# A change to a kernel

A Trainium2 kernel in raw Bass. Each change is traced through the code before it is run; then its result is given, and at the end why.

## The inputs

From the reference program:

~~~python
D_MODEL = 1024
BATCH = 1
SEQ = 256
DEPTH = 1
GRID_W = 64
D_MIX = D_MODEL
HEAD_DIM = 64
N_Q_HEADS = 8
N_KV_HEADS = 2
GQA_GROUP = N_Q_HEADS // N_KV_HEADS
ATTN_W = N_Q_HEADS * HEAD_DIM
KV_W = N_KV_HEADS * HEAD_DIM
LRU_W = D_MIX - ATTN_W
LRU_BLOCKS = 8
LRU_BW = LRU_W // LRU_BLOCKS
LRU_C = 8.0
CONV_W = 4
CONV_PAD_L = 2
ROPE_THETA = 10000.0
ROPE_HALF = HEAD_DIM // 2
Q_BLOCK = 128
N_EXPERTS = 32
TOP_K = 4
D_FF = D_MODEL
SWIGLU_ALPHA = 1.702
SWIGLU_LIMIT = 7.0
MOE_BLOCK = 256
NORM_EPS = 1e-5
IN_W = ATTN_W + 2 * KV_W + 2 * LRU_W
DEPTH_2 = 2
MEM_LEN = 256
N_EVEN = (DEPTH_2 + 1) // 2
N_ODD = DEPTH_2 // 2
EPS = 1e-6
A_HEADS = 4
A_WIDTH = D_MODEL // 2
HEAD_DIM_2 = A_WIDTH // A_HEADS
IDX_HEADS = 16
IDX_DIM = 64
TOPK_MAX = 256
ROPE_THETA_2 = 500000.0
POOL_WINDOWS = (2, 4, 8, 16)
B_WIDTH = D_MODEL - A_WIDTH
POOL_GROUP = B_WIDTH // len(POOL_WINDOWS)
AB_SIZES = (A_WIDTH, A_WIDTH, A_WIDTH, B_WIDTH, IDX_HEADS * IDX_DIM, IDX_HEADS, IDX_DIM)
C_HEADS = 4
def setup_inputs(seed=0):
    out = dict(first_inputs(seed))
    for name, value in second_inputs(seed + 1).items():
        if name != "x":
            out[name + "_2"] = value
    return out
def setup_inputs(seed=0):
    import zlib
    import numpy as np
    out = dict(_drawn_inputs(seed))
    spreads = {}
    factors = {'b_gate': 7.039,
     'b_up': 8.0,
     'b_down': 6.932,
     'norm_cross_2': 8.0,
     'norm_mem_2': 5.876,
     'a_q_norm_2': 8.0,
     'a_k_norm_2': 8.0,
     'conv_b_in_2': 5.544,
     'conv_dw_b_2': 3.117,
     'conv_ln_b_2': 6.406,
     'cross_q_norm_2': 8.0,
     'cross_k_norm_2': 8.0}
    for name, (base, spread) in spreads.items():
        noise = np.random.default_rng([zlib.crc32(name.encode()), seed]).standard_normal(out[name].shape)
        drawn = base * np.exp(spread * noise) if base else spread * noise
        out[name] = __import__('jax').numpy.asarray(drawn.astype(out[name].dtype))
    for name, factor in factors.items():
        out[name] = (out[name] * factor).astype(out[name].dtype)
    return out
~~~

## The kernel

This version passes the check below. Parts that the changes do not touch are left out, as marked.

~~~python
from contextlib import ExitStack
import numpy as np
import concourse.bass as bass
from concourse import mybir
F32 = mybir.dt.float32
I32 = mybir.dt.int32
ALU = mybir.AluOpType
ACT = mybir.ActivationFunctionType
AX = mybir.AxisListType.X
P = 128
T = 256
D = 1024
C = D // P
UNIT = 2048
RING = 12
E = 32
NARROW = 64
WIDE = 128
BLOCKS = T // WIDE
# ... lines 20 to 24 left out
IDX = 64
# ... lines 26 to 35 left out
AT = {}
N_UNITS = 0
for _name, _n in PLAN:
    AT[_name] = N_UNITS
# ... lines 40 to 69 left out
TABLES = [("cos1", T), ("sin1", T), ("cos2", T), ("sin2", T), ("cos3", T), ("sin3", T), ("rot1", P),
          ("ident", P), ("ones", P), ("heads", P), ("before", P), ("iota", T),
# ... lines 72 to 77 left out
RES = {1: 0, 3: 1, 4: 2, 5: 3, 6: 4, 7: 5}
STATS = (0, 2, 3, 5, 7, 9, 11, 13)
DEVS = (0, 2, 4, 8, 10, 12, 14, 16)
SCALED = {0: 0, 2: 1, 3: 2, 4: 3, 5: 4, 6: 5, 7: 6}
# ... lines 82 to 87 stand in the diff
LINKED = JOBS + 12
OUTPUTS = ("co0", "conv_out", "co1")
W_AT, Q_AT, T_AT = {}, {}, {}
_w = _q = _t = 0
# ... lines 92 to 98 left out
class Chain:
    def __init__(self, eng, sem, offset=0):
        self.eng, self.sem, self.offset, self.n = eng, sem, offset, 0
    def mark(self, ins):
        ins.then_inc(self.sem, 1)
        self.n += 1
    def settle(self):
        self.eng.wait_ge(self.sem, self.offset + self.n)
    def link(self, ins):
        self.mark(ins)
        self.settle()
def build(nc, x, mem, stream, vecs, tables, moe_b, b_down, w_router, b_router, mem_kv, out):
    with ExitStack() as ctx:
# ... lines 112 to 116 left out
        xT = sb("xT", [P, C, T])
        xn = sb("xn", [P, C, T])
        xg = sb("xg", [P, C, T])
# ... lines 120 to 145 left out
        flag = sb("flag", [P, 1], I32)
        load = sb("load", [P, E], I32)
        PS = [ctx.enter_context(nc.psum_tensor(f"bank{i}", [P, 512], F32)) for i in range(8)]
        def V(name, i=0, n=1):
            return vec[:, VAT[name] + i:VAT[name] + i + n]
        def tb(name):
            return tab[:, TAT[name]:TAT[name] + dict(TABLES)[name]]
# ... lines 153 to 160 left out
        def two(bank):
            return PS[bank][:, :].rearrange("p (a t) -> p a t", a=2)
        def over(ap, n):
            return ap.unsqueeze(1).broadcast_to((P, n, ap.shape[-1]))
        def along(ap, n):
            return ap.unsqueeze(2).broadcast_to((ap.shape[0], ap.shape[1], n))
# ... lines 167 to 188 left out
        yS = reg(6656, D)
        G = reg(7680, 2, E + 1)
# ... lines 191 to 195 left out
        exr = reg(8080, 2, E)
        gs = reg(8144, 4)
        cnt = reg(8150, 2)
        GT = reg(8192, T)
        bd = reg(8448, 2 * P)
        sel = reg(9472, 2, WIDE)
        selg = reg(9728, 2, WIDE)
        selgT = reg(9984, T)
# ... lines 204 to 296 left out
        S = {n: sem(n) for n in names}
        moe_sem_names = """sel_ready selg_ready selT_mm selT_ready xa_mm xgt_ready xs_mm xs_ready y_mm y_ready
            y_zero y_half wscat_mm chain chain2
            g_mm g_ready u_mm u_ready tg_mm tu_mm sig_in sig_ready h_ready""".split()
        M = {n: sem(f"moe_{n}") for n in moe_sem_names}
# ... lines 302 to 309 left out
        def _(sp):
            def load_table(first, last, done):
                lo, hi = TAT[first], TAT[last] + dict(TABLES)[last]
                sp.dma_start(tab[:, lo:hi], tables[:, lo:hi]).then_inc(done, 16)
            sp.dma_start(vec[:, 0:C], vecs[:, 0:C]).then_inc(S["x_loaded"], 16)
            for p in range(4):
                sp.dma_start(xT[:, 2 * p:2 * p + 2, :], x[:, 2 * p:2 * p + 2, :]).then_inc(piece_sem(p), 16)
                sp.dma_start(ring[:, 0, 512 * p:512 * (p + 1)], stream[0][:, 512 * p:512 * (p + 1)])\
                    .then_inc(piece_sem(p), 16)
            for u in range(HELD):
                if u == 2:
                    sp.dma_start(ring[:, HELD, :], mem).then_inc(S["mem_loaded"], 16)
# ... lines 322 to 325 left out
                if u:
                    sp.dma_start(ring[:, u, :], stream[u]).then_inc(landed[u], 16)
                else:
                    sp.dma_start(vec[:, C:NV], vecs[:, C:NV]).then_inc(S["vec_loaded"], 16)
                    load_table("ident", "ones", S["vec_loaded"])
            for dst, src in ((wr, w_router), (br, b_router), (mbias, moe_b)):
                sp.dma_start(dst[:], src).then_inc(S["router_loaded"], 16)
            load_table("cos2", "sin3", S["router_loaded"])
            load_table("before", "rcount", S["router_loaded"])
            def keep(e, j):
                u = AT["moe"] + 12 * e + j
                n = UNIT // len(kept[j])
                for i, part in enumerate(kept[j]):
                    sp.dma_start(part, stream[u][:, n * i:n * (i + 1)]).then_inc(S["kept_loaded"], 16)
            for u in range(HELD, EARLY + RING):
                if slot_of(u) == HELD:
                    sp.wait_ge(S["mixed_ready"], 4)
                    for j in (8, 9, 7):
                        keep(KEPT[0], j)
                    sp.wait_ge(S["o_mm"], 8)
                    sp.wait_ge(S["ksum_mm"], 4)
                    for j in (10, 11):
                        keep(KEPT[0], j)
                    sp.wait_ge(S["k_spilled"], 16)
                    sp.wait_ge(S["v_spilled"], 16)
                    sp.wait_ge(S["units_done"], EARLY)
                elif slot_of(u) < HELD:
                    sp.wait_ge(S["units_done"], u - HELD + 1)
                sp.dma_start(ring[:, slot_of(u), :], stream[u]).then_inc(landed[slot_of(u)], 16)
            turns = (N_UNITS - EARLY) // RING
            def load_slot(i, s):
                sp.wait_ge(S["units_done"], i * RING + (EARLY + s - RING + 1))
                sp.dma_start(ring[:, s, :], stream[i * RING + (EARLY + s)]).then_inc(landed[s], 16)
            def mark_slot(i, s):
                sp.wait_ge(S["units_done"], i * RING + (EARLY + s - RING + 1))
                sp.dma_start(ring[0:16, s, 0:16], stream[i * RING + (EARLY + s)][0:16, 0:16])\
                    .then_inc(landed[s], 16)
            for s in range(RING):
                if s == MOE_AT:
                    sp.wait_ge(S["sq_ready"], 8)
                    sp.wait_ge(S["xg_ready"], 2 * C)
                    sp.wait_ge(S["tok_mm"], 5)
                    keep(KEPT[0], 6)
                load_slot(1, s)
            def turns_of(first, last):
                with sp.Fori(first, last) as i:
                    for s in range(RING):
                        load_slot(i, s)
            def turns_kept(e):
# ... lines 375 to 380 left out
            sp.wait_ge(S["units_done"], AT["moe"] + 12 * (KEPT[0] + 1))
            for n, j in enumerate(KEPT_UNITS):
# ... lines 383 to 388 left out
            for u in range(EARLY + turns * RING, N_UNITS):
                sp.wait_ge(S["units_done"], u - RING + 1)
                sp.dma_start(ring[:, slot_of(u), :], stream[u]).then_inc(landed[slot_of(u)], 16)
            for j in range(4):
                sp.wait_ge(S["res_ready"], 4 * 6 + j + 1)
                sp.dma_start(out[:, 2 * j:2 * j + 2, :], xT[:, 2 * j:2 * j + 2, :]).then_inc(S["out_stored"], 16)
            sp.wait_ge(S["out_stored"], 64)
        @block.gpsimd
        def _(pool):
# ... lines 398 to 403 left out
            pool.dma_start(mem_kv[2].rearrange("p (a t) -> p a t", a=8), xg[:, :, :]).then_inc(S["mem_back"], 16)
# ... lines 405 to 407 left out
            pool.dma_start(bd[:, :], b_down).then_inc(S["bd_loaded"], 16)
            pool.memset(G[:, :, E:E + 1], 0.0).then_inc(S["pads_ready"], 1)
# ... lines 410 to 412 left out
            pool.memset(yS[:, 0:256], 0.0).then_inc(M["y_zero"], 1)
            pool.memset(yS[:, 256:512], 0.0).then_inc(M["y_ready"], 1)
            pool.memset(selgT, 0.0).then_inc(M["selT_ready"], 1)
            pool.wait_ge(S["xmoe_ready"], 4)
# ... lines 417 to 420 left out
            def swap_index(i, dst, src):
                pool.wait_ge(S["irot_in"], 64 * i)
                for g in (0, 8, 64, 72):
                    h = g ^ 8
                    pool.dma_start(dst[g:g + 8], src[h:h + 8]).then_inc(S["irot_in"], 16)
# ... lines 426 to 450 left out
            pool.dma_start(xg[:, :, :], mem_kv[2].rearrange("p (a t) -> p a t", a=8)).then_inc(S["mem_back"], 16)
        @block.tensor
        def _(pe):
            def tile(u, t, n=P):
# ... lines 455 to 470 stand in the diff
            def normed(n):
                return S["xn_ready"], 4 * SCALED[n], 2
            def stat(n):
                pe.wait_ge(S["ssum_ready"], n + 1)
                for b in range(2):
                    for c in range(2):
                        mm = pe.matmul(PS[stat_bank(n)][:, b:b + 1], sq[:, c, b * P:(b + 1) * P], tb("ones")[:, 0:1],
                                       start=(c == 0), stop=(c == 1))
                if n == 2:
                    pe.wait_ge(S["unsum_ready"], 1)
                    for b in range(2):
                        mm = pe.matmul(PS[stat_bank(n)][:, 2 + b:3 + b], un[:, 0, b * P:(b + 1) * P],
                                       tb("ones")[:, 0:1], start=True, stop=True)
                mm.then_inc(S["stat_mm"], 1)
            def spread(n):
                pe.wait_ge(S["std_ready"], DEVS[n] + (4 if n == 2 else 2))
                for bank, src in ((4, nst), (7, nst2)) if n == 2 else ((stat_bank(n), nst),):
                    for b in range(2):
                        mm = pe.matmul(PS[bank][:, b * P:(b + 1) * P], src[:, b:b + 1].broadcast_to((P, P)),
                                       tb("ident"), start=True, stop=True)
                mm.then_inc(S["stat_mm"], 1)
            def first_unit(n, u, dst):
                stationary(u, dst, xg, gained(n), {(0, 7): lambda: stat(n), (1, 4): lambda: spread(n)})
            def products(ws, u, kn, x, sums, regions, names, opens=False, closes=False):
# ... lines 495 to 498 left out
                for p in names:
                    a, b = use[p]
                    for k in range(kn):
                        lhs = ws[a][:, k * P:(k + 1) * P] if isinstance(a, int) else tile(u, at[a] + k)
                        mm = pe.matmul(regions[p], lhs, b[:, k, :], start=opens and p == names[0] and k == 0,
                                       stop=closes and p == names[-1] and k == kn - 1, skip_group_check=True)
# ... lines 505 to 536 left out
            def part_linear(u, bank, rhs, ks, opens, ready, ms=(0, 1)):
                if opens:
                    await_unit(u)
                for m in ms:
                    for k in ks:
                        if m == 0 and ready:
                            pe.wait_ge(ready[0], ready[1] + k)
# ... lines 544 to 595 left out
            pe.matmul(PS[7][:, 0:T], tb("ones"), kst[0][:, 0, :], start=True, stop=True).then_inc(S["mstat_mm"], 1)
# ... lines 597 to 695 left out
            def paired_scores(p):
# ... lines 697 to 700 left out
                for b in range(2):
                    for h in range(2):
                        rows = slice(64 * h, 64 * (h + 1))
# ... lines 704 to 707 left out
            def paired_outputs(p):
# ... lines 709 to 711 left out
                for kb in range(2):
                    for h in range(2):
                        rows = slice(64 * h, 64 * (h + 1))
# ... lines 715 to 749 left out
            def router(chunks):
                for k in chunks:
                    pe.wait_ge(S["xg_ready"], C + k + 1)
                    r = slice(E * (k % 4), E * (k % 4 + 1))
                    mm = pe.matmul(PS[5][r, T:2 * T], wr[:, k, :], xg[:, k, :], start=(k < 4), stop=(k >= 4),
                                   skip_group_check=True)
                return mm
            def logits_major():
                pe.wait_ge(S["lg_ready"], 1)
                for tk in range(2):
                    mm = pe.transpose(PS[5][:, tk * P:(tk + 1) * P], quart[:, tk * P:(tk + 1) * P], tb("ident"))
                mm.then_inc(S["rout_mm"], 1)
            def tokens_major(g):
                bank = PS[6 + g % 2]
                if g >= 2:
                    pe.wait_ge(S["tok_ready"], g - 1)
                for c in range(4):
                    mm = pe.transpose(bank[:, c * P:(c + 1) * P],
                                      xg[:, 4 * (g % 2) + c, (g // 2) * P:(g // 2 + 1) * P], tb("ident"))
                mm.then_inc(S["tok_mm"], 1)
            def preload(chunks):
                for c in chunks:
                    pe.matmul(PS[c // 2][:, (c % 2) * T:(c % 2 + 1) * T], tb("ident"), xT[:, c, :],
                              start=(c % 2 == 0), stop=False, skip_group_check=True)
            pe.wait_ge(S["router_loaded"], 80)
            router((0, 1, 2, 3, 4, 5))
            preload((0, 1))
# ... lines 777 to 781 left out
            preload((2, 3, 4, 5))
            pe.wait_ge(S["mask_ready"], 1)
            cp = PS[5][:, 64:64 + 3 * E].rearrange("p (a e) -> p a e", a=3)
            pe.matmul(cp[:, 0, :], tb("before"), msk[:, 0, :], start=True, stop=True)
            for g, w in ((1, "before"), (2, "ones")):
                pe.matmul(cp[:, g, :], tb("ones"), msk[:, 0, :], start=True, stop=False)
                mm = pe.matmul(cp[:, g, :], tb(w), msk[:, 1, :], start=False, stop=True)
# ... lines 789 to 808 stand in the diff
                    mm = pe.transpose(bank[:, tk * P:(tk + 1) * P], selg[:, tk, :], tb("ident"))
                    if frees and tk == 0:
                        mm.then_inc(S["units_done"], 1)
                mm.then_inc(M["selT_mm"], 1)
            def pick_tokens(n, w):
                pe.wait_ge(M["sel_ready"], n + 1)
                for tk in range(2):
                    for h in range(2):
                        at = 512 * (h ^ w)
                        mm = pe.matmul(PS[4][NARROW * h:NARROW * (h + 1), :],
                                       sel[:, tk, NARROW * h:NARROW * (h + 1)], xtok[:, tk, at:at + 512],
                                       start=(tk == 0), stop=(tk == 1))
                mm.then_inc(M["xa_mm"], 1)
            def turn_tokens(n, w):
                pe.wait_ge(M["xgt_ready"], nth(n, w))
                for c in range(4):
                    mm = pe.transpose(PS[5][:, c * P:(c + 1) * P], xgt[:, c * P:(c + 1) * P], tb("ident"))
                mm.then_inc(M["xs_mm"], 1)
            def scatter_halves(n, part):
                if part == 0:
                    pe.wait_ge(M["y_zero"], n + 1)
                for c in ((0, 4, 1, 5), (2, 6, 3, 7))[part]:
                    rows = slice(NARROW * (c // 4), NARROW * (c // 4 + 1))
# ... lines 832 to 837 stand in the diff
                if isinstance(e, int) and j in kept:
                    at = D * kk + 512 * h
                    part = UNIT // len(kept[j])
                    return kept[j][at // part][:, at % part:at % part + 512]
                return ring[:, expert_slot(j), D * kk + 512 * h:D * kk + 512 * (h + 1)]
            def turn_wide(n, w, kind):
# ... lines 844 to 848 left out
                for c in range(4):
                    mm = pe.transpose(PS[4 + (w ^ kind)][:, c * P:(c + 1) * P],
                                      (gA, uA)[kind][w][:, c * P:(c + 1) * P], tb("ident"))
                mm.then_inc(M[("tg_mm", "tu_mm")[kind]], 1)
            def turn(n, w, kind):
# ... lines 854 to 857 left out
                for c in range(4):
                    mm = pe.transpose(PS[6 + kind][:, c * P:(c + 1) * P],
                                      (gA, uA)[kind][w][:, c * P:(c + 1) * P], tb("ident"))
                mm.then_inc(M[("tg_mm", "tu_mm")[kind]], 1)
            def narrow_pass(n, e):
                for name in ("xa_mm", "xs_mm"):
# ... lines 864 to 900 left out
            def wide_pass(n, e, frees):
# ... lines 902 to 960 left out
                turn_tokens(n + 1, 0)
                pe.wait_ge(M["selT_ready"], n + 2)
                for c in range(C):
# ... lines 964 to 967 left out
                    mm = pe.matmul(PS[c // 2][:, (c % 2) * T:(c % 2 + 1) * T], yS[:, c * P:(c + 1) * P],
                                   selgT[:, :], start=False, stop=False, skip_group_check=True)
                    if frees and c == 0:
                        mm.then_inc(S["units_done"], 1)
                mm.then_inc(M["wscat_mm"], 1)
# ... lines 973 to 980 stand in the diff
                pe.nop()
            def kept_expert(e):
                here = pe.bass.cur_bb
                pe.wait_ge(M["xs_ready"], nth(e, 0))
                pe.br_cond(tokens_of(e) < NARROW + 1, f"pe_narrow{e}", f"pe_wide{e}")
# ... lines 986 to 990 left out
            def expert_in_blocks(e):
                for b in range(BLOCKS):
                    pe.wait_ge(M["xs_ready"], nth(e * BLOCKS + b, 0))
                    wide_pass(e * BLOCKS + b, e, b == BLOCKS - 1)
            def experts(one, kept_one):
                slots = {pe.engine: LOOP_SLOT}
                places = []
                for n, (first, last) in enumerate(((0, KEPT[0]), (KEPT[0] + 1, KEPT[1]), (KEPT[1] + 1, E))):
                    with pe.bass.Fori(first, last, engines=[pe.engine], head_slot=slots) as e:
                        one(e)
                    if n < 2:
# ... lines 1002 to 1028 stand in the diff
            for k in range(C):
                pe.wait_ge(S["xn_ready"], 4 * SCALED[2] + k // 2 + 1)
                pe.matmul(PS[5][:, 0:T], tile(u, k), xn[:, k, :], start=(k == 0), stop=(k == C - 1))
            for b in range(2):
# ... lines 1033 to 1037 left out
            stationary(AT["iqb"], two(2), xn)
            stationary(AT["iqb"] + 1, two(3), xn)
            def index_scores(p):
# ... lines 1041 to 1043 left out
                for b in range(2):
                    keys = (b + 1) * P
                    for h in (2 * p, 2 * p + 1):
                        rows = slice(IDX * (h % 2), IDX * (h % 2 + 1))
                        mm = pe.matmul(two(INDEX_BANKS[h % 4])[:, b, 0:keys], iqr[rows, p, b * P:(b + 1) * P],
                                       ikn[rows, 0:keys], start=True, stop=True)
                        if b:
                            mm.then_inc(S["iscore_mm"], 1)
            for j in range(4):
# ... lines 1053 to 1056 left out
                stationary((AT["dk"] + j), two(2 + j % 2), xn)
# ... lines 1058 to 1238 left out
            def taps():
                c = ON_PE[0]
                pe.wait_ge(S["hp_ready"], c + 1)
                for t in range(TAPS):
                    pe.wait_ge(S["diag_ready"], t + 1)
                    for h in range(2):
                        mm = pe.matmul(PS[4 + t % 2][halves[(h + t) % 2], 0:T], diag[halves[h], t % NDIAG, :],
                                       hp[halves[h], c, t:t + T], start=(t < 2), stop=(t == TAPS - 2),
                                       skip_group_check=True)
# ... lines 1248 to 1270 left out
            for i, c in enumerate((0, 1, 2, 3) + ON_PE + (4, 5, 6)):
                if c in ON_PE:
                    pe.wait_ge(S["hc_pe"], ON_PE.index(c) + 1)
                else:
                    pe.wait_ge(S["hc_dve"], c + 1)
                mm = pe.matmul(PS[0][:, 0:T], tb("ones"), hc[:, c, :], start=(i == 0), stop=(i == C - 1))
# ... lines 1277 to 1280 left out
            pe.matmul(PS[1][:, 0:T], tb("ones"), sq[:, 0, :], start=True, stop=True).then_inc(S["lnsum_mm"], 1)
# ... lines 1282 to 1290 left out
            assert AT["ffn1"] + 3 * NG + 1 == N_UNITS
            pe.br("pe_done")
            for e, here in kept_from:
                pe.bass.switch_bb(f"pe_wide{e}", parent=here)
# ... lines 1295 to 1306 stand in the diff
        def _(act):
            chain = Chain(act, S["act_chain"])
            def f(out_, in_, fn, **kw):
                return act.activation(out_, in_, fn, **kw)
            def squares(n, j):
# ... lines 1312 to 1318 stand in the diff
            def deviation(n, eps):
                if n == 0:
                    act.wait_ge(S["vec_loaded"], 32)
                act.wait_ge(S["stat_mm"], STATS[n] + 1)
                f(nst[:, :], PS[stat_bank(n)][:, 0:2], ACT.Sqrt, scale=1.0 / D, bias=V(eps)).then_inc(S["std_ready"], 1)
            def copy_spread(n):
                act.wait_ge(S["stat_mm"], STATS[n] + 2)
                f(rb[:, :], PS[7 if n == 2 else stat_bank(n)][:, 0:T], ACT.Copy).then_inc(S["rb_ready"], 1)
# ... lines 1327 to 1331 left out
            def norm_behind(name, n):
                for j in range(4):
                    if j:
# ... lines 1335 to 1338 left out
                        f(out_part[:, 0:2, :], PS[OUT_BANKS[j][0]][:, 0:2 * P].rearrange("p (a t) -> p a t", a=2),
                          ACT.Copy).then_inc(S["quad_copied"], 1)
# ... lines 1341 to 1345 left out
            def heads(first, count, scale, src, evacuate, fill=None, fill_sum=None, copied=None):
# ... lines 1347 to 1360 left out
                for a in range(first, first + count):
# ... lines 1362 to 1366 left out
                    f(pT[:, a % 2, :, :], two(6 + a % 2), ACT.Copy).then_inc(S["pT_ready"], 1)
# ... lines 1368 to 1403 left out
            for j in range(2):
                act.wait_ge(S["units_done"], AT["lru_gate"] + j + 1)
                f(lgate[:, 2 * j:2 * j + 2, :], two(j), ACT.Copy).then_inc(S["lgate_ready"], 1)
# ... lines 1407 to 1473 left out
            for a in range(8):
# ... lines 1475 to 1478 left out
                f(pT[:, a % 2, :, :], two(6 + a % 2), ACT.Copy).then_inc(S["pT_ready"], 1)
# ... lines 1480 to 1482 left out
                if a % 2:
                    act.wait_ge(S["o_mm"], a + 1)
                    f(at1[:, a // 2, :], two(4)[:, 0, :], ACT.Copy).then_inc(S["o_ready"], 2)
# ... lines 1486 to 1491 left out
            f(quart, PS[5][:, T:2 * T], ACT.Copy).then_inc(S["lg_ready"], 1)
            deviation(1, "eps5")
            f(small[:, 24:25], V("eps6"), ACT.Exp)
            act.wait_ge(S["lg_ready"], 3)
            for tk in range(2):
                last = f(exr[:, tk, :], lg[:, tk, 0:E], ACT.Exp, bias=gs[:, tk:tk + 1])
            last.then_inc(S["gex_ready"], 1)
            act.wait_ge(S["std_ready"], DEVS[1] + 2)
            for g in range(4):
                act.wait_ge(S["tok_mm"], g + 1)
                f(xtok[:, g // 2, 512 * (g % 2):512 * (g % 2) + 512], PS[6 + g % 2][:, :], ACT.Identity,
# ... lines 1503 to 1511 stand in the diff
                f(xgt, PS[4][:, :], ACT.Copy).then_inc(M["xgt_ready"], 1)
            def copy_xs(n):
                act.wait_ge(M["xs_mm"], nth(n, 0))
                f(xs[:, :, :], PS[5][:, :].rearrange("p (c n) -> p c n", c=4), ACT.Copy).then_inc(M["xs_ready"], 1)
            def widen_xs(n):
                act.wait_ge(M["xs_ready"], nth(n, 0))
                f(xw[:, 0:4, 0:NARROW], xs[:, :, 0:NARROW], ACT.Copy)
                f(xw[:, 4:8, NARROW:WIDE], xs[:, :, NARROW:WIDE], ACT.Copy)
                act.wait_ge(M["xs_mm"], nth(n, 1))
                pb = PS[5][:, :].rearrange("p (c n) -> p c n", c=4)
                f(xw[:, 4:8, 0:NARROW], pb[:, :, 0:NARROW], ACT.Copy)
                f(xw[:, 0:4, NARROW:WIDE], pb[:, :, NARROW:WIDE], ACT.Copy).then_inc(M["xs_ready"], 1)
            def selected(n, bank):
                act.wait_ge(M["selT_mm"], n + 1)
                f(selgT, bank[:, 0:T], ACT.Copy).then_inc(M["selT_ready"], 1)
            def halves(n):
                for kind in range(2):
                    name, dst = (("g", gA), ("u", uA))[kind]
                    act.wait_ge(M[f"{name}_mm"], nth(n, 0))
                    f(dst[0], PS[4 + kind][:, :], ACT.Copy).then_inc(M[f"{name}_ready"], 1)
                act.wait_ge(M["sig_in"], nth(n, 0))
                f(sg, ge[0], ACT.Sigmoid, scale=1.702).then_inc(M["sig_ready"], 1)
            def wide_halves(n):
                for w in range(2):
                    act.wait_ge(M["g_mm"], nth(n, w))
                    f(gA[w], PS[4 + w][:, :], ACT.Copy).then_inc(M["g_ready"], 1)
# ... lines 1538 to 1541 left out
                f(uA[0], PS[6][:, :], ACT.Copy).then_inc(M["u_ready"], 1)
                copy_picked(n + 1, 0)
                act.wait_ge(M["u_mm"], nth(n, 1))
                f(uA[1], PS[7][:, :], ACT.Copy).then_inc(M["u_ready"], 1)
            def act_pass(n, wide):
# ... lines 1547 to 1558 left out
                if wide:
                    selected(n, PS[4])
                    act.wait_ge(M["y_mm"], n + 1)
                    f(yS[:, 0:512], PS[6][:, :], ACT.Copy).then_inc(M["y_half"], 1)
                    f(yS[:, 512:D], PS[7][:, :], ACT.Copy).then_inc(M["y_ready"], 1)
                    copy_xs(n + 1)
                else:
                    copy_xs(n + 1)
                    act.wait_ge(M["y_mm"], n + 1)
                    f(yS[:, 0:512], PS[6][:, :], ACT.Copy).then_inc(M["y_ready"], 1)
# ... lines 1569 to 1593 stand in the diff
            f(nst2[:, :], nst2[:, :], ACT.Sqrt, scale=1.0 / D, bias=V("eps6")).then_inc(S["std_ready"], 1)
            copy_spread(2)
            act.wait_ge(S["pads_ready"], 7)
            act.wait_ge(S["units_done"], AT["ikiw"] + 1)
            f(tv[:, 0, 0:T], PS[5][:, 0:T], ACT.Copy).then_inc(S["iq_ready"], 1)
            f(iw[:, :, :], PS[5][:, T:T + 32].rearrange("p (a b) -> p a b", a=2), ACT.Copy, scale=1.0 / 32)\
                .then_inc(S["iw_ready"], 1)
            for j in range(2):
                act.wait_ge(S["units_done"], AT["iqb"] + j + 1)
                f(iqr[:, 4 + 2 * j:6 + 2 * j, :], two(2 + j), ACT.Copy).then_inc(S["iq_ready"], 1)
# ... lines 1604 to 1628 left out
            for j in range(2):
                act.wait_ge(S["units_done"], AT["u"] + j + 1)
                f(up[:, 2 * j:2 * j + 2, 16:272], two(2 + j), ACT.Copy).then_inc(S["uv_ready"], 1)
            act.wait_ge(S["units_done"], AT["dv"] + 2)
            for b in range(2):
                f(dv[:, b, :], PS[6 + b][:, :], ACT.Copy).then_inc(S["uv_ready"], 1)
# ... lines 1635 to 1673 left out
            def ffn(l):
# ... lines 1675 to 1681 left out
                def copy_products(i):
                    act.wait_ge(S["quad_mm"], Q_AT[f"ffn{l}"] + i + 1)
                    if i < JOBS:
                        dst, bank = copied[i % 2], 4 + (i + 2) % 4
                    else:
                        dst, bank = down_part[:, 0:2, :], 2 * (i - JOBS)
# ... lines 1688 to 1730 left out
            f(crossed, PS[5][:, 0:T], ACT.Copy).then_inc(S["cross_ready"], 1)
# ... lines 1732 to 1755 left out
        def _(dve):
            chain = Chain(dve, S["dve_chain"])
            link, mark, settle = chain.link, chain.mark, chain.settle
            tt, ts, stt = dve.tensor_tensor, dve.tensor_scalar, dve.scalar_tensor_tensor
            def gains(n, j, gain):
# ... lines 1761 to 1767 stand in the diff
                    g = gfm[:, c:c + 1] if n == 2 else V(gain, c)
                    ts(xg[:, c, :], xT[:, c, :], g, None, ALU.mult).then_inc(S["xg_ready"], 1)
            def add_squares(n, j):
                dve.wait_ge(S["sq_ready"], 4 * n + j + 1)
                settle()
                if j:
                    o = tt(sq[:, 0:2, :], sq[:, 0:2, :], sq[:, 2 * j:2 * j + 2, :], ALU.add)
                    if j < 3:
                        mark(o)
                    else:
                        o.then_inc(S["ssum_ready"], 1)
            def weighted_squares(c):
                if c == 0:
                    link(ts(un[:, 0, :], sq[:, 0, :], gf2[:, 0:1], None, ALU.mult))
                else:
                    o = stt(un[:, 0, :], sq[:, c, :], gf2[:, c:c + 1], un[:, 0, :], ALU.mult, ALU.add)
                    if c < C - 1:
                        link(o)
                    else:
                        o.then_inc(S["unsum_ready"], 1)
            def rescale(n):
                dve.wait_ge(S["std_ready"], DEVS[n] + 1)
                dve.reciprocal(nst[:, :], nst[:, :]).then_inc(S["std_ready"], 1)
                normalize(n)
            def normalize(n):
                dve.wait_ge(S["xg_ready"], C * n + C)
                dve.wait_ge(S["rb_ready"], SCALED[n] + 1)
                for j in range(4):
                    tt(xn[:, 2 * j:2 * j + 2, :], xg[:, 2 * j:2 * j + 2, :], over(rb[:, :], 2), ALU.mult)\
                        .then_inc(S["xn_ready"], 1)
            def scale_first(u, bank, dst, done):
                dve.wait_ge(S["units_done"], u + 1)
                tt(dst, two(bank), over(rb[:, :], 2), ALU.mult).then_inc(done, 1)
# ... lines 1801 to 1881 left out
            def heads(first, count, scale, between=None, sparse=False, paired=False):
                def maxima(a):
# ... lines 1884 to 1901 left out
                    else:
                        ts(nmax, mx[:, :], -1.0 if sparse else -scale, None, ALU.mult).then_inc(S["nmax_ready"], 1)
# ... lines 1904 to 1936 left out
            ts(ea, ea, -1.0, None, ALU.mult).then_inc(S["lam_exp"], 1)
# ... lines 1938 to 1970 left out
            ts(rate_p, ser, 8.0, None, ALU.mult).then_inc(S["lam_exp"], 1)
# ... lines 1972 to 2040 left out
            def key_reciprocals(l):
                dve.wait_ge(S["kstd_ready"], l + 1)
                part = ksum[:, 8 * l:8 * l + 8]
                dve.reciprocal(part, part).then_inc(S["krec_ready"], 1)
# ... lines 2045 to 2062 left out
            mark(dve.tensor_reduce(lg2[:, :, 0:E], PS[5][:, 0:2 * P].rearrange("p (k r e) -> p k e r", k=2, r=4), AX,
                                   ALU.add))
            dve.wait_ge(S["std_ready"], DEVS[1] + 1)
            dve.reciprocal(nst[:, :], nst[:, :]).then_inc(S["std_ready"], 1)
            dve.wait_ge(S["std_ready"], DEVS[1] + 2)
            settle()
            mark(stt(lg[:, 0, 0:E], lg2[:, 0, 0:E], nst[:, 0:1], br[:, :], ALU.mult, ALU.add))
            stt(lg[:, 1, 0:E], lg2[:, 1, 0:E], nst[:, 1:2], br[:, :], ALU.mult, ALU.add)\
                .then_inc(S["lg_ready"], 1)
            settle()
            dve.wait_ge(S["lg_ready"], 2)
            for tk in range(2):
                mark(dve.max(m8[:, tk, :], lg[:, tk, 0:E]))
            settle()
            ts(gs[:, 0:2].unsqueeze(2), m8[:, :, 0:1], -1.0, None, ALU.mult).then_inc(S["lg_ready"], 1)
            link(dve.memset(m8[:, :, 4:8], 3.0e38))
            for tk in range(2):
                mark(dve.match_replace(lg2[:, tk, 0:E + 4], m8[:, tk, :], lg[:, tk, 0:E + 4], FAR))
            settle()
            ts(msk[:, :, :], lg2[:, :, 0:E], 0.9 * FAR, None, ALU.is_le).then_inc(S["mask_ready"], 1)
# ... lines 2083 to 2103 stand in the diff
                    o = ts(sel[:, tk, :], io, key[:, tk, bass.ds(e, 1)], None, ALU.is_equal)
                    if general:
                        last = o
                    else:
                        step.link(o)
                        last = stt(sel[:, tk, :], io, key2[:, tk, bass.ds(e, 1)], sel[:, tk, :],
                                   ALU.is_equal, ALU.add)
                    if tk == 0:
                        step.mark(last)
                last.then_inc(M["sel_ready"], 1)
            def weigh(n, e, step):
                dve.wait_ge(M["sel_ready"], n + 1)
                step.settle()
                for tk in range(2):
                    last = ts(selg[:, tk, :], sel[:, tk, :], G[:, tk, bass.ds(e, 1)], None, ALU.mult)
                last.then_inc(M["selg_ready"], 1)
            def swiglu(n, e, w, wide, step):
# ... lines 2121 to 2125 left out
                def spread(v):
                    return v.unsqueeze(3).broadcast_to((P, 4, 1, WIDE) if wide else (P, 4, 2, NARROW))
                gb, ub = (PS[4 + w], PS[5 - w]) if wide else (PS[6], PS[7])
                g_, u_, s_ = ge[w], ue[w], (sg, gA[0])[w]
                def gate():
                    dve.wait_ge(M["tg_mm"], nth(n, w))
                    step.link(tt(cast(g_), cast(gb[:, :]), spread(bias[0]), ALU.add))
                    ts(g_, g_, 7.0, None, ALU.min).then_inc(M["sig_in"], 1)
                def product():
                    dve.wait_ge(M["tu_mm"], nth(n, w))
                    step.link(tt(cast(u_), cast(ub[:, :]), spread(bias[1]), ALU.add))
                    step.link(ts(u_, u_, 7.0, -7.0, ALU.min, ALU.max))
# ... lines 2138 to 2144 left out
            def dve_pass(n, e, nb, ne, wide, general, chain_at, chain2_at):
                step = Chain(dve, M["chain"], chain_at)
                step2 = Chain(dve, M["chain2"], chain2_at)
                dve.wait_ge(M["xa_mm"], 2 * n + 2)
                dve.wait_ge(M["selg_ready"], n + 1)
                select(n + 1, ne, nb, general, step)
# ... lines 2151 to 2161 left out
                weigh(n + 1, ne, step)
                if wide:
                    dve.wait_ge(M["wscat_mm"], n + 1)
                    dve.memset(yS[:, 0:512], 0.0).then_inc(M["y_zero"], 1)
                else:
                    dve.sem_inc(M["y_zero"], 1)
                    dve.sem_inc(M["chain2"], STEPS2)
                    dve.sem_inc(M["sig_in"], 1)
# ... lines 2170 to 2193 stand in the diff
                        dve_pass(e, e, 0, e + 1, False, False, at, e * STEPS2)
# ... lines 2195 to 2207 stand in the diff
                add_squares(2, j)
            dve.wait_ge(S["std_ready"], DEVS[2] + 1)
            link(dve.reciprocal(nst[:, :], nst[:, :]))
            link(tt(nst2[:, :], nst[:, :], nst[:, :], ALU.mult))
            tt(nst2[:, :], PS[stat_bank(2)][:, 2:4], nst2[:, :], ALU.mult).then_inc(S["std_ready"], 1)
            dve.wait_ge(S["std_ready"], DEVS[2] + 3)
            link(dve.reciprocal(nst2[:, :], nst2[:, :]))
            tt(nst2[:, :], nst2[:, :], nst[:, :], ALU.mult).then_inc(S["std_ready"], 1)
            normalize(2)
            for j in range(2):
                scale_first(AT["iqa"] + j, j, iqr[:, 2 * j:2 * j + 2, :], S["un_ready"])
            for k in range(C):
                mark(stt(xT[:, k, :], xT[:, k, :], V("final", k), PS[4][:, 0:T], ALU.mult, ALU.mult))
            settle()
            def index_rotary(i, src, rot, dst):
                n = 2 if len(src.shape) == 3 else 1
                cos, sin = (over(tb("cos3"), 2), over(tb("sin3"), 2)) if n == 2 else (tb("cos3"), tb("sin3"))
# ... lines 2225 to 2228 left out
                tt(dst, part, rot, ALU.add).then_inc(S["iqn_ready"], 1)
# ... lines 2230 to 2465 left out
def lay_out_stream(a):
# ... lines 2467 to 2471 left out
    first = s[AT["lru_x"]]
# ... lines 2473 to 2507 left out
    for l in range(2):
# ... lines 2509 to 2515 left out
        for p in range(3):
            rows = np.zeros((D, D), np.float32)
# ... lines 2518 to 2613 left out
~~~

## The check

Each version is built for the chip and then run in the instruction-level simulator with its race detector on. The run must end, and the outputs must be finite and agree with the reference within bounds. A version can fail by a data race, a semaphore race, a deadlock, NaN or inf, wrong values, a read of memory that it has not written, or a refusal by the build. The simulator fills memory that was never written with NaN and refuses most reads of bytes that still belong to an earlier tile.

## Change 1, to the kernel above

~~~diff
--- before.py
+++ after.py
@@ -82,6 +82,10 @@
 UNSCALED = {2: 0, 3: 2, 4: 3, 5: 4, 6: 5, 7: 6}
 def stat_bank(n):
     return 4 if n == 1 else 6
+def pair_order(n):
+    return (0, 2, 1, 3) if n == 2 else (0, 1, 2, 3)
+def chunk_order(n):
+    return [c for j in pair_order(n) for c in (2 * j, 2 * j + 1)]
 def cross_norm(l):
     return 3 + 3 * l
 JOBS = 2 * NG - 2
@@ -455,16 +459,16 @@
                 return ring[:, slot_of(u), t * P:t * P + n]
             def await_unit(u):
                 pe.wait_ge(landed[slot_of(u)], 16 * loads_of(u))
-            def stationary(u, dst, rhs, ready=None, after=None):
+            def stationary(u, dst, rhs, ready=None, after=None, order=range(C)):
                 await_unit(u)
                 for m in range(2):
-                    for k in range(C):
+                    for i, k in enumerate(order):
                         if ready is not None and m == 0:
-                            pe.wait_ge(ready[0], ready[1] + k // ready[2] + 1)
-                        mm = pe.matmul(dst[:, m, :], tile(u, m * C + k), rhs[:, k, :], start=(k == 0),
-                                       stop=(k == C - 1))
-                        if after is not None and (m, k) in after:
-                            after[m, k]()
+                            pe.wait_ge(ready[0], ready[1] + i // ready[2] + 1)
+                        mm = pe.matmul(dst[:, m, :], tile(u, m * C + k), rhs[:, k, :], start=(i == 0),
+                                       stop=(i == C - 1))
+                        if after is not None and (m, i) in after:
+                            after[m, i]()
                 mm.then_inc(S["units_done"], 1)
             def gained(n):
                 return S["xg_ready"], C * n, 1
@@ -789,20 +793,21 @@
             mm.then_inc(S["cnt_mm"], 1)
             tokens_major(2)
             tokens_major(3)
-            preload((6, 7))
             def gates_major():
                 pe.wait_ge(S["lg_ready"], 4)
                 for tk in range(2):
                     for r in range(P // E):
-                        mm = pe.matmul(PS[7][E * r:E * (r + 1), tk * P:(tk + 1) * P], G[:, tk, 0:E], tb("ident"),
-                                       start=True, stop=True)
+                        mm = pe.matmul(PS[4][E * r:E * (r + 1), tk * P:(tk + 1) * P], G[:, tk, 0:E],
+                                       tb("ident"), start=True, stop=True, skip_group_check=True)
                 mm.then_inc(S["tok_mm"], 1)
-            def first_tokens():
-                pe.wait_ge(S["tok_ready"], 4)
-                pick_tokens(0, 0)
-                gates_major()
-                turn_tokens(0, 0)
-                pe.wait_ge(S["tok_ready"], 5)
+            def down_biases():
+                pe.wait_ge(S["bd_loaded"], 16)
+                for c in (0, 2, 4, 6, 1, 3, 5, 7):
+                    rows = slice(E * (c // 2), E * (c // 2 + 1))
+                    pe.matmul(PS[c // 2][:, (c % 2) * T:(c % 2 + 1) * T], bd[rows, (c % 2) * P:(c % 2 + 1) * P],
+                              GT[rows, :], start=False, stop=False, skip_group_check=True)
+            gates_major()
+            preload((6, 7))
             def select_T(n, frees, bank):
                 pe.wait_ge(M["selg_ready"], n + 1)
                 for tk in range(2):
@@ -832,6 +837,15 @@
                     pe.matmul(PS[c // 2][:, (c % 2) * T:(c % 2 + 1) * T],
                               yS[rows, (c % 4) * P:(c % 4 + 1) * P], selgT[rows, :], start=False,
                               stop=False, skip_group_check=True)
+            def last_scatter(n):
+                pe.wait_ge(M["y_zero"], n + 1)
+                for c in (0, 4, 1, 5, 2, 6, 3, 7):
+                    rows = slice(NARROW * (c // 4), NARROW * (c // 4 + 1))
+                    mm = pe.matmul(PS[c // 2][:, (c % 2) * T:(c % 2 + 1) * T],
+                                   yS[rows, (c % 4) * P:(c % 4 + 1) * P], selgT[rows, :], start=False,
+                                   stop=True, skip_group_check=True)
+                    if c % 2:
+                        mm.then_inc(S["moe_mm"], 1)
             def await_expert_unit(e, j):
                 pe.wait_ge(landed[expert_slot(j)], e * 16 + 16 * expert_loads(j))
             def weights(e, j, kk, h):
@@ -973,8 +987,9 @@
             def tokens_of(e):
                 return pe.value_load(load[0:1, bass.ds(e, 1)], min_val=0, max_val=T)
             def expert(e):
+                tokens = tokens_of(e)
                 pe.wait_ge(M["xs_ready"], nth(e, 0))
-                with pe.If(tokens_of(e) < NARROW + 1):
+                with pe.If(tokens < NARROW + 1):
                     narrow_pass(e, e)
                 with pe.Else():
                     wide_pass(e, e, True)
@@ -1002,27 +1017,22 @@
                         pe.wait_ge(S["kept_loaded"], kept_count * (n + 1))
                         places.append(kept_one(KEPT[n]))
                 return places
+            pe.wait_ge(S["tok_ready"], 5)
+            pick_tokens(0, 0)
             pe.wait_ge(S["flag_ready"], 1)
             most = pe.value_load(flag[0:1, 0:1], min_val=0, max_val=T)
+            turn_tokens(0, 0)
+            down_biases()
             entry = pe.bass.cur_bb
             pe.br_cond(most > WIDE, "pe_general", "pe_common")
             pe.bass.switch_bb("pe_common", parent=entry)
-            first_tokens()
             kept_from = experts(expert, kept_expert)
             pe.wait_ge(M["y_ready"], E + 1)
             pe.wait_ge(M["selT_ready"], E + 1)
-            scatter_halves(E, 0)
-            scatter_halves(E, 1)
+            last_scatter(E)
             pe.br("pe_rest")
             pe.bass.switch_bb("pe_rest", parent=entry)
-            pe.wait_ge(S["bd_loaded"], 16)
-            for c in (0, 2, 4, 6, 1, 3, 5, 7):
-                rows = slice(E * (c // 2), E * (c // 2 + 1))
-                mm = pe.matmul(PS[c // 2][:, (c % 2) * T:(c % 2 + 1) * T], bd[rows, (c % 2) * P:(c % 2 + 1) * P],
-                               GT[rows, :], start=False, stop=True, skip_group_check=True)
-                if c % 2:
-                    mm.then_inc(S["moe_mm"], 1)
-            stationary(AT["iqa"], two(0), xg, gained(2))
+            stationary(AT["iqa"], two(0), xg, gained(2), order=chunk_order(2))
             stationary(AT["iqa"] + 1, two(1), xg, None, {(0, 7): lambda: stat(2), (1, 6): lambda: spread(2)})
             u = AT["ikiw"]
             await_unit(u)
@@ -1295,12 +1305,10 @@
                 wide_pass(e, e, True)
                 pe.br(f"pe_kept{e}_done")
             pe.bass.switch_bb("pe_general", parent=entry)
-            first_tokens()
             experts(expert_in_blocks, expert_in_blocks)
             pe.wait_ge(M["y_ready"], E * BLOCKS + 1)
             pe.wait_ge(M["selT_ready"], E * BLOCKS + 1)
-            scatter_halves(E * BLOCKS, 0)
-            scatter_halves(E * BLOCKS, 1)
+            last_scatter(E * BLOCKS)
             pe.br("pe_rest")
             pe.bass.switch_bb("pe_done", parent=entry)
         @block.scalar
@@ -1312,7 +1320,7 @@
                 if n == 0:
                     act.wait_ge(piece_sem(j), piece_count(j))
                 elif n == 2:
-                    act.wait_ge(S["xmoe_ready"], j + 1)
+                    act.wait_ge(S["xmoe_ready"], pair_order(2).index(j) + 1)
                 else:
                     act.wait_ge(S["res_ready"], 4 * RES[n] + j + 1)
                 f(sq[:, 2 * j:2 * j + 2, :], xT[:, 2 * j:2 * j + 2, :], ACT.Square).then_inc(S["sq_ready"], 1)
@@ -1503,9 +1511,9 @@
                   scale=nst[:, g // 2:g // 2 + 1])\
                     .then_inc(S["tok_ready"], 1)
             def first_tokens():
+                act.wait_ge(S["tok_mm"], 5)
+                f(GT[:, :], PS[4][:, 0:T], ACT.Copy).then_inc(S["tok_ready"], 1)
                 copy_picked(0, 0)
-                act.wait_ge(S["tok_mm"], 5)
-                f(GT[:, :], PS[7][:, 0:T], ACT.Copy).then_inc(S["tok_ready"], 1)
                 copy_xs(0)
             def copy_picked(n, w):
                 act.wait_ge(M["xa_mm"], nth(n, w))
@@ -1569,25 +1577,24 @@
                     selected(n, PS[7])
                     for name in ("g_ready", "u_ready", "sig_ready"):
                         act.sem_inc(M[name], 1)
+            first_tokens()
             act.wait_ge(S["flag_ready"], 1)
             most = act.value_load(flag[0:1, 0:1], min_val=0, max_val=T)
             with act.If(most > WIDE):
-                first_tokens()
                 with act.Fori(0, E) as e:
                     for b in range(BLOCKS):
                         act_pass(e * BLOCKS + b, True)
             with act.Else():
-                first_tokens()
                 with act.Fori(0, E) as e:
                     with act.If(act.value_load(load[0:1, bass.ds(e, 1)], min_val=0, max_val=T) < NARROW + 1):
                         act_pass(e, False)
                     with act.Else():
                         act_pass(e, True)
                     act.nop()
-            for j in range(4):
-                act.wait_ge(S["moe_mm"], j + 1)
+            for i, j in enumerate(pair_order(2)):
+                act.wait_ge(S["moe_mm"], i + 1)
                 f(xT[:, 2 * j:2 * j + 2, :], two(j), ACT.Copy).then_inc(S["xmoe_ready"], 1)
-            for j in range(4):
+            for j in pair_order(2):
                 squares(2, j)
             deviation(2, "eps5")
             act.wait_ge(S["std_ready"], DEVS[2] + 2)
@@ -1761,7 +1768,7 @@
                 if n == 0:
                     dve.wait_ge(piece_sem(j), piece_count(j))
                 elif n == 2:
-                    dve.wait_ge(S["xmoe_ready"], j + 1)
+                    dve.wait_ge(S["xmoe_ready"], pair_order(2).index(j) + 1)
                 else:
                     dve.wait_ge(S["res_ready"], 4 * RES[n] + j + 1)
                 for c in (2 * j, 2 * j + 1):
@@ -2083,21 +2090,20 @@
             dve.wait_ge(S["mask_ready"], 1)
             dve.wait_ge(S["gex_ready"], 1)
             link(tt(exr[:, :, :], exr[:, :, :], msk[:, :, :], ALU.mult))
+            link(dve.tensor_reduce(gs[:, 2:4], exr[:, :, :], AX, ALU.add))
+            link(dve.reciprocal(gs[:, 2:4], gs[:, 2:4]))
+            tt(G[:, :, 0:E], exr[:, :, :], along(gs[:, 2:4], E), ALU.mult).then_inc(S["lg_ready"], 1)
             dve.wait_ge(S["cnt_mm"], 1)
             cp = PS[5][:, 64:64 + 3 * E].rearrange("p (a e) -> p a e", a=3)
+            mark(dve.tensor_reduce(cnt[:, 0:1], cp[:, 2, :], AX, ALU.max))
             link(stt(key[:, :, 0:E], cp[:, 0:2, :], 1.0, msk[:, :, :], ALU.add, ALU.mult))
+            mark(ts(cnt[:, 1:2], cnt[:, 0:1], float(WIDE), None, ALU.is_le))
             link(ts(key[:, :, 0:E], key[:, :, 0:E], -1.0, None, ALU.add))
             nar = lg2[:, 0, 0:E]
-            link(ts(nar, cp[:, 2, :], float(NARROW), None, ALU.is_le))
+            link(ts(nar, cp[:, 2, :], float(NARROW), cnt[:, 1:2], ALU.is_le, ALU.mult))
             link(tt(msk[:, :, :], msk[:, :, :], over(nar, 2), ALU.mult))
             link(stt(key2[:, :, 0:E], key[:, :, 0:E], float(NARROW + 1), msk[:, :, :], ALU.add, ALU.mult))
             link(ts(key2[:, :, 0:E], key2[:, :, 0:E], -1.0, None, ALU.add))
-            mark(dve.tensor_copy(load[:, :], cp[:, 2, :]))
-            link(dve.tensor_reduce(cnt[:, 0:1], cp[:, 2, :], AX, ALU.max))
-            dve.tensor_copy(flag[:, :], cnt[:, 0:1]).then_inc(S["flag_ready"], 1)
-            link(dve.tensor_reduce(gs[:, 2:4], exr[:, :, :], AX, ALU.add))
-            link(dve.reciprocal(gs[:, 2:4], gs[:, 2:4]))
-            tt(G[:, :, 0:E], exr[:, :, :], along(gs[:, 2:4], E), ALU.mult).then_inc(S["lg_ready"], 1)
             def select(n, e, b, general, step):
                 io = tb("iota")[:, b * WIDE:(b + 1) * WIDE]
                 for tk in range(2):
@@ -2170,24 +2176,23 @@
                     dve.sem_inc(M["h_ready"], 1)
                 assert step.n == (STEPS_G if general else STEPS)
             STEPS, STEPS_G, STEPS2 = 7, 5, 4
+            dve.wait_ge(S["router_loaded"], 80)
+            first = Chain(dve, M["chain"])
+            select(0, 0, 0, False, first)
+            mark(dve.tensor_copy(load[:, :], cp[:, 2, :]))
+            settle()
+            dve.tensor_copy(flag[:, :], cnt[:, 0:1]).then_inc(S["flag_ready"], 1)
+            dve.wait_ge(S["lg_ready"], 4)
+            weigh(0, 0, first)
             dve.wait_ge(S["flag_ready"], 1)
-            dve.wait_ge(S["router_loaded"], 80)
             most = dve.value_load(flag[0:1, 0:1], min_val=0, max_val=T)
             with dve.If(most > WIDE):
-                first = Chain(dve, M["chain"])
-                select(0, 0, 0, True, first)
-                dve.wait_ge(S["lg_ready"], 4)
-                weigh(0, 0, first)
                 with dve.Fori(0, E) as e:
                     for b in range(BLOCKS):
                         n = e * BLOCKS + b
                         dve_pass(n, e, (b + 1) % BLOCKS, e + (b + 1) // BLOCKS, True, True,
                                  n * STEPS_G + first.n, n * STEPS2)
             with dve.Else():
-                first = Chain(dve, M["chain"])
-                select(0, 0, 0, False, first)
-                dve.wait_ge(S["lg_ready"], 4)
-                weigh(0, 0, first)
                 with dve.Fori(0, E) as e:
                     at = e * STEPS + first.n
                     with dve.If(dve.value_load(load[0:1, bass.ds(e, 1)], min_val=0, max_val=T) < NARROW + 1):
@@ -2195,13 +2200,10 @@
                     with dve.Else():
                         dve_pass(e, e, 0, e + 1, True, False, at, e * STEPS2)
                     dve.nop()
-            for j in range(4):
+            for j in pair_order(2):
                 gains(2, j, None)
-            dve.wait_ge(S["sq_ready"], 4 * 2 + 1)
-            weighted_squares(0)
-            weighted_squares(1)
-            for j in range(1, 4):
-                dve.wait_ge(S["sq_ready"], 4 * 2 + j + 1)
+            for i, j in enumerate(pair_order(2)):
+                dve.wait_ge(S["sq_ready"], 4 * 2 + i + 1)
                 weighted_squares(2 * j)
                 weighted_squares(2 * j + 1)
             for j in range(4):
~~~

### Trace

1. The diff, in order.
- New `pair_order(2)` = (0,2,1,3), `chunk_order(2)` = 0,1,4,5,2,3,6,7.
- `stationary` gets `order`; start, stop, waits and `after` keys follow position i.
- `gates_major` targets PS[4] instead of PS[7] and runs before `preload((6, 7))`; `first_tokens` on PE dissolves; `down_biases` adds into banks 0-3.
- `last_scatter` closes banks 0-3 and increments `moe_mm`.
- `expert` reads `load` before its `xs_ready` wait.
- PE: `tok_ready` 5, pick, flag, turn, biases, then branch; the old bias block is gone.
- ACT: GT copy comes first, from PS[4], once before the branch; bank copies and squares follow pair order.
- DVE: G before `cnt_mm`; `cnt[:, 1:2]` enters `nar`; one first `select`/`weigh` before the branch; gains and weighted squares in pair order.

2. `stationary`. For callers without `order`, i equals k and nothing moves. For `iqa`, m=0 waits `xg_ready` at 16+i+1. Gains run in pair order: increments 17, 18 are chunks 0, 1; 19, 20 are 4, 5; 21, 22 are 2, 3; 23, 24 are 6, 7. The PE reads 0,1,4,5,2,3,6,7, the same sequence. start falls on i=0 and stop on i=7.

3. PS[4] as the new gate bank. Could ACT still be reading the norm-1 statistic there? `deviation(1)` reads PS[4] and raises `std_ready`; DVE waits for that before its reciprocal, and `lg_ready` 4 comes after it. `gates_major` waits `lg_ready` 4. The attention copy out of `two(4)` stands earlier on ACT, before the same increment. Each of the eight matmuls has start=True, M=32 output at partition 32r. The Trainium skill's PSUM page says start clears bits and not data, so the tk=1 matmul in quadrant r leaves the tk=0 columns intact. Shape: G [128,32] against ident gives [32,128].

4. GT against `pick_tokens`. ACT waits `tok_mm` 5, copies PS[4] to GT and raises `tok_ready` to 5. PE waits 5 before picking into PS[4], so the overwrite cannot meet the read. The value 5 also covers the four `xtok` copies, which precede it on the one engine incrementing it.

5. Deadlock around this start-up. `gates_major` needs `lg_ready` 4, now issued by DVE before its `cnt_mm` wait; it needs `mask_ready` and `gex_ready`, both independent of it. `tokens_major(3)` needs `tok_ready` 2, given by ACT after `tok_mm` 2. The pick needs `sel_ready` 1, which DVE issues before `flag`; PE waits on the flag only after the pick. ACT needs `xa_mm` 1 and then `xs_mm` 1: PE reaches the turn after the flag, and DVE's flag depends on no ACT step after `gex_ready`. No cycle.

6. PS[5]. DVE's `load` copy reads `cp[:, 2, :]` (columns 128-159) after `select`, later than before. Does `turn_tokens(0, 0)`, which writes all 512 columns, meet it? `mark` then `settle()` precede the flag copy, and PE waits `flag_ready` before the turn. The other `cp` reads are settled by earlier links. Pick and gates write bank 4, not 5. Closed by that settle.

7. The `cnt` chain. The max is marked, and the following `link` settles a count that includes it; `cnt[:, 1:2]` is then written and settled by the next link. `nar` uses it as a [P,1] fp32 scalar beside an immediate, with one PSUM tensor input: legal on VectorE. `cnt` is two columns at 8150, and `gs` ends at 8148. G at 7680 gets columns 0-31 of each half, and Pool's memset touches only column 32.

8. General case. The first `select` is now the non-general form. With max > 128, `cnt[:, 1:2]` = 0, so `nar` and `msk` are 0 and key2 = -1, matching no iota value; the second term adds 0. Chain count: two links plus one mark = 3. The general form also links nothing, so its old count was 1; does 3 break offsets? Both loops use `first.n` of this one chain, so offsets become n*5+3 and e*7+3, and `M["chain"]` really stands at 3. Consistent.

9. `down_biases`. `preload` opens each bank with start on the even chunk; the odd chunk finds clear bits and overwrites; the biases add after chunks 6 and 7, since `preload((6, 7))` stands ahead. GT is ready by `tok_ready` 5, bd by `bd_loaded` 16. Pool issues that DMA before its `xmoe_ready` wait; the waits at 405-407 are left out. Different row groups (32*(c//2)) go to different banks, so no two row tiles share a bank here. Each branch adds the biases once.

10. `last_scatter`. Order 0,4,1,5,2,6,3,7; `moe_mm` rises after 1, 5, 3, 7, finishing banks 0, 2, 1, 3. ACT copies `two(j)` for j = 0,2,1,3 at 1..4. The skill's TensorE page has matmuls completing in program order. Rows 0-63 serve c<4 and 64-127 the rest, in disjoint banks. The waits `y_ready`, `selT_ready` and `y_zero` at E+1 (or 65 in blocks) remain.

11. Reuse of bank 0. `iqa` writes it at `xg_ready` 17, which follows `xmoe_ready` 1, after ACT's copy of bank 0. ACT may then still read bank 2 or others, which is no collision. `iqa+1` into bank 1 follows all 24 gains. xT's last matmul reader before the experts, the preload, precedes `moe_mm`.

12. Squares. ACT's position i produces pair j; DVE waits 8+i+1 and uses 2j, 2j+1. Chunk 0 is first and 7 last, so the initialising branch and the `unsum_ready` branch still hit the ends. `add_squares` begins after value 12, and its rewrite of `sq[:, 0:2]` follows linked reads.

13. SP's `keep(KEPT[0], 6)` waits `tok_mm` 5, which now comes before the pick. Is its target still in use? The accompanying waits, `sq_ready` 8 and `xg_ready` 16, fit sq or xg. The xg readers, router and `tokens_major`, precede the fifth increment on PE; the sq readers precede `std_ready`, hence `lg_ready` 4. The destination itself is left out; the printed lines show no late reader.

14. `load` in `expert`: its write is settled before `flag_ready`, on which PE has waited. ACT also waits for the flag before its reads.

15. Weighing. No fault was found. The riskiest new access is the gate transpose in PS[4], closed by `lg_ready` 4 ahead and `pe.wait_ge(S["tok_ready"], 5)` behind; next is the earlier `tok_mm` 5 seen by SP. The forecast is a pass, with residual doubt in the unseen kept-unit placement and Pool's waits before bd.

Verdict before the run: it passes the check (chance of passing: 82 in 100).

### Result

The version failed with a data race.

~~~text
RaceCondition: Single-core race (core 0)
WRITE(xT) without proper synchronization with prior op READ(xT) which is PE instruction #450, but this WRITE is only synchronized with PE instructions through #449. The current op is SDMA packets on HWDGE queue of SP (qSPDynamicHW) engines 0,1,2,3,4,5,6,7,8,9,10,11,12,13,14,15 (#58 on engine 0).
Prior Instruction I-1612 :  PE Matmult out=[dt.float32@bank3_set:[[512, 128], [1, 256]]] in=[dt.float32@xT_set+1536:[[2048, 128], [1, 256]], dt.float32@tab_set+1664:[[3008, 128], [1, 128]]] start_tensor_calc=True stop_tensor_calc=False tile_size=(128, 128) tile_position=(0, 0) 
Current Instruction I-139 :  SP DMACopy wait:S[tok_mm]>=5 out=[dt.float32@xT_set:[[2048, 128], [1, 2048]]] in=[dt.float32@in_stream_set+25690112:[[2048, 128], [1, 2048]]] queue=qSPDynamicHW mode=Copy oob_is_err=True cce_op=AluOpType.bypass single_packet=False ant_dge_precooked=True  update:S[kept_loaded]+=16
~~~

## Trying a fix

SP's copy of the kept unit overwrites all 2048 columns of `xT` after `tok_mm` 5. That wait covers PE only through #449, while PE #450 still reads `xT` at offset 1536 = 6 * 256, chunk 6, into bank 3: the first matmul of `preload((6, 7))`. In `tok_mm`, `tokens_major(0)` to `tokens_major(3)` give 1 to 4 and the last matmul of `gates_major` gives 5. The change moved `gates_major()` ahead of `preload((6, 7))`, so SP's `keep(KEPT[0], 6)` no longer waits for chunks 6 and 7; the next matmul, chunk 7, is equally exposed. A repair must complete both reads before increment 5. Putting the preload before the gates restores this for SP without a new semaphore, and keeps the gates in `PS[4]` and the biases after the preload.

~~~diff
--- before.py
+++ after.py
@@ -807,6 +807,6 @@
                     pe.matmul(PS[c // 2][:, (c % 2) * T:(c % 2 + 1) * T], bd[rows, (c % 2) * P:(c % 2 + 1) * P],
                               GT[rows, :], start=False, stop=False, skip_group_check=True)
+            preload((6, 7))
             gates_major()
-            preload((6, 7))
             def select_T(n, frees, bank):
                 pe.wait_ge(M["selg_ready"], n + 1)
~~~

The fifth `tok_mm` increment now follows every preload read of `xT` on the in-order PE, so SP's existing wait covers chunks 6 and 7. No count changes. The preload uses bank 3 and waits on nothing new, so no cycle arises, and `down_biases` still adds after it. The remaining risk is a second fault hidden by this one, in the early bias additions, Pool's left-out waits or the moved `load` copy; none was found. Chance of passing: 88 in 100.

The patched version passed the check.

The run confirms that both chunk reads now finish before SP's write; the patched version was not run on a chip. It cures the fault and adds no wait. It gives up one part of the change: the gates no longer run ahead of `preload((6, 7))`. "A repair must complete both reads before increment 5" is too narrow: SP could instead wait for a signal that PE raises after the reads. No other printed place needs mending.

## Why change 1 failed

A write that reuses bytes must be ordered after every prior read of them by another engine. A wait on a counted semaphore that a compute instruction raises covers that engine's compute instructions at or before the increment, and what that engine had itself waited for; it does not cover what stands behind the increment. The TensorE page of the Trainium skill has matmuls completing in program order. Before the change that order, together with SP's wait for `tok_mm` 5, protected these reads, since the preload stood ahead of the last counted increment; SP had no wait naming the preload itself.

On a chip nothing orders the two either, and the architecture page calls unsynchronised access a real hazard. Expert data read as residual would give wrong sums. DMA latency may often hide it; not run.

The trace in hindsight. Step 13 went wrong. It took the wait's neighbours, `sq_ready` 8 and `xg_ready` 16, to "fit sq or xg", and concluded that "the printed lines show no late reader". Those increments also mark the ends of reads of `xT`: `squares` reads `xT` into `sq`, and the gains read `xT` into `xg`. `xT` is [P, 8, 256], one unit, and in the printed code the next compute write to it after these reads is the ACT copy that raises `xmoe_ready`. It was therefore the candidate to test.

Step 1 recorded the reordering, and step 9 used it for the biases only. Step 11 named the preload as `xT`'s last matmul reader before the experts but compared it with `moe_mm`, never with `tok_mm` 5. Step 15 ranked the earlier `tok_mm` 5 as second risk and left doubt about the kept-unit placement, yet stated that no fault was found and forecast a pass. Steps 8 and 10 hold, and the patched version leaves what they check as it was.

To carry over. When an instruction that raises a counted semaphore moves ahead of others on its engine, list every waiter on that value and every read or write that now falls behind it. If the waiter reuses a buffer, test each buffer whose readers its neighbouring waits cover, sources as well as destinations.
